# A change to a kernel

A Trainium2 kernel in raw Bass. Each change is traced through the code before it is run; then its result is given, and at the end why.

## The inputs

From the reference program:

~~~python
D_MODEL = 1024
BATCH = 1
SEQ = 512
DEPTH = 2
MEM_LEN = 256
D_FF = 2816
D_CONV = 512
CONV_WIDTH = 31
D_SGU = 512
SGU_GROUPS = 4
SGU_CHUNK = 128
SGU_GROUP_DIM = D_SGU // SGU_GROUPS
NSA_HEADS = 8
NSA_KV_GROUPS = 2
NSA_HEADS_PER_GROUP = NSA_HEADS // NSA_KV_GROUPS
NSA_HEAD_DIM = 64
CMP_LEN = 32
CMP_STRIDE = 16
SEL_BLOCK = 64
TOP_N = 16
WINDOW = 512
Q_BLOCK = 128
X_HEADS = 4
X_HEAD_DIM = 128
N_BRANCHES = 3
NEG_INF = -1e30
FORCE_SCORE = 1e4
EPS = 1e-6
COLS_CONV = 2 * D_CONV
COLS_SGU = 2 * D_SGU
COLS_Q = NSA_HEADS * NSA_HEAD_DIM
COLS_KV = 3 * 2 * NSA_KV_GROUPS * NSA_HEAD_DIM
COLS_NSA_GATE = NSA_HEADS * 3
COLS_MERGE = N_BRANCHES * D_MODEL
IN_COLS = COLS_CONV + COLS_SGU + COLS_Q + COLS_KV + COLS_NSA_GATE + COLS_MERGE
SPLITS = [COLS_CONV,
          COLS_CONV + COLS_SGU,
          COLS_CONV + COLS_SGU + COLS_Q,
          COLS_CONV + COLS_SGU + COLS_Q + COLS_KV,
          COLS_CONV + COLS_SGU + COLS_Q + COLS_KV + COLS_NSA_GATE]
~~~

The reference program's inputs, by name, type and shape:

~~~text
x: float32 [1, 512, 1024]
mem: float32 [1, 256, 1024]
norm_ffn1: float32 [2, 1024]
ffn1_wi: float32 [2, 1024, 5632]
ffn1_wo: float32 [2, 2816, 1024]
norm_mix: float32 [2, 1024]
w_in: float32 [2, 1024, 6424]
conv_w: float32 [2, 31, 512]
conv_b: float32 [2, 512]
conv_ln_g: float32 [2, 512]
conv_ln_b: float32 [2, 512]
conv_out: float32 [2, 512, 1024]
sgu_norm: float32 [2, 512]
sgu_ws: float32 [2, 4, 128, 128]
sgu_b: float32 [2, 4, 128]
sgu_out: float32 [2, 512, 1024]
nsa_q_norm: float32 [2, 64]
nsa_k_norm: float32 [2, 3, 64]
cmp_pe: float32 [2, 2, 32, 64]
cmp_w1: float32 [2, 2, 2048, 64]
cmp_w2: float32 [2, 2, 64, 64]
nsa_out: float32 [2, 512, 1024]
w_out: float32 [2, 1024, 1024]
norm_xattn: float32 [2, 1024]
mem_norm: float32 [2, 1024]
xq: float32 [2, 1024, 512]
xkv: float32 [2, 1024, 1024]
xq_norm: float32 [2, 128]
xk_norm: float32 [2, 128]
xo: float32 [2, 512, 1024]
norm_ffn2: float32 [2, 1024]
ffn2_wi: float32 [2, 1024, 5632]
ffn2_wo: float32 [2, 2816, 1024]
~~~

## The kernel

This version passes the check below. Parts that the changes do not touch are left out, as marked.

~~~python
from contextlib import ExitStack
import concourse.bass as bass
from concourse import mybir
F32 = mybir.dt.float32
F32R = mybir.dt.float32r
BF16 = mybir.dt.bfloat16
ALU = mybir.AluOpType
ACT = mybir.ActivationFunctionType
AX_X = mybir.AxisListType.X
P = 128
EPS = 1e-6
NEG = -1e30
def trunk(nc, x, mem, norm_ffn1, ffn1_wi, ffn1_wo, norm_mix, w_in, conv_w, conv_b, conv_ln_g,
# ... lines 14 to 16 left out
    _, T, D = x.shape
    L = norm_ffn1.shape[0]
    M = mem.shape[1]
    F = ffn1_wo.shape[1]
    CONV_W, DC = conv_w.shape[1:]
    GROUPS, CHUNK = sgu_b.shape[1:]
    DS = sgu_norm.shape[1]
    DH = nsa_q_norm.shape[1]
# ... lines 25 to 32 left out
    KD = D // P
    KB = DC // P
    TT = T // P
# ... lines 36 to 40 left out
    PAIRS = HEADS // KVG
# ... lines 42 to 51 left out
    U_NG = U_Q1 + 1
    U_QP2 = U_NG + 2
    U_G = U_QP2 + 2
    U_XKV = U_G + 48
# ... lines 56 to 62 stand in the diff
    with ctx:
        def sb(name, shape, dt=F32):
            return ctx.enter_context(nc.sbuf_tensor(name, shape, dt))
        raw = sb("raw", [P, 2, KD, P])
        wH = sb("wH", [P, 4, KD, P], F32R)
        wL = sb("wL", [P, 4, KD, P], F32R)
        xT = sb("xT", [P, KD, T])
        gxH = sb("gxH", [P, KD, T], F32R)
        gxL = sb("gxL", [P, KD, T], F32R)
        hH = sb("hH", [P, 8, T], F32R)
        hL = sb("hL", [P, 8, T], F32R)
        big = sb("big", [P, 8 * T])
        convb = sb("convb", [P, 4 * (T + CONV_W - 1) + 4 * T])
        qT = sb("qT", [P, 4, T])
# ... lines 77 to 99 left out
        ones = sb("ones", [P, P])
# ... lines 101 to 115 left out
        g8 = sb("g8", [P, PAIRS + 1])
        islope = sb("islope", [P, PAIRS])
        mst = sb("mst", [P, 2])
        NP_ROWS = 126
        NPAR = NP_ROWS + 4 * CONV_W
        pall = sb("pall", [P, L + 1, NPAR])
        par = sb("par", [P, NPAR])
# ... lines 123 to 133 left out
        xnat = big[:, :].rearrange("p (a d) -> p a d", a=TT)
        sil, sr, hb = tmp3[:, 0, :], tmp3[:, 1, :], tmp3[:, 2, :]
# ... lines 136 to 149 left out
        ctab = convb[:, 0:4 * P].rearrange("p (a c) -> p a c", a=4)
        G_F1, G_MIX, G_X, G_MEM, G_F2 = 0, 8, 16, 24, 32
# ... lines 152 to 155 left out
        pg = ctx.enter_context(nc.psum_tensor("pg", [P, 4, T], F32))
        pA = ctx.enter_context(nc.psum_tensor("pA", [P, 4, T], F32))
        pS, pT, pO = pA[:, 0:2, :], pA[:, 2, :], pA[:, 3, :]
# ... lines 159 to 164 left out
        def probs(s):
            w = T if s % 2 == 0 else T // 2
            at = 0 if s % 2 == 0 else 4 * T
# ... lines 168 to 199 left out
        NSC = len(SLOT)
        def gate_unit(n):
            return U_G + (n if n < 2 else 2 * n - 1)
# ... lines 203 to 209 stand in the diff
            return KD
        XSTEP = {key: n for n, key in enumerate(
            [("z", 0), ("z", 1), (0, 0), (0, 1), ("z", 2), (1, 0), (1, 1), ("z", 3),
# ... lines 213 to 216 left out
        def sig(name, per_layer, lead=0):
            rises[name] = (per_layer, lead)
            return ctx.enter_context(nc.semaphore(name))
        def risen(s, layer, n):
            per_layer, lead = rises[s.name]
            return layer * per_layer + (lead + n)
        landed = [sig(f"landed{i}", 32 * (U // 2)) for i in range(2)]
        split_h = sig("split_h", U)
        split_l = sig("split_l", U, 2)
        unit_mm = sig("unit_mm", U, 4)
        evac = sig("evac", U, 8)
# ... lines 228 to 248 left out
        ng_in = sig("ng_in", 1)
        ng_sig = sig("ng_sig", 1)
# ... lines 251 to 296 left out
        x_exp = sig("x_exp", 4)
        x_p = sig("x_p", 4)
# ... lines 299 to 310 stand in the diff
        fin_act = ctx.enter_context(nc.semaphore("fin_act"))
        fin_dve = ctx.enter_context(nc.semaphore("fin_dve"))
        FIN = (fin_act, fin_act, fin_act, fin_dve, fin_act, fin_dve, fin_act, fin_dve)
        def fin_count(n):
            return FIN[:n + 1].count(FIN[n])
        stored = ctx.enter_context(nc.semaphore("stored"))
        pconst = ctx.enter_context(nc.semaphore("pconst"))
        block = ctx.enter_context(nc.Block())
        BR = {"B": 4, "A": 0, "C": 4}
        CT = 0
        BRANCH = (1, 0, 2)
        @block.sync
# ... lines 323 to 332 stand in the diff
                s = u % 2
                sp.wait_ge(split_l, risen(split_l, l, u - 1 + 4 * i))
                half = kt // 2
                for h in (1, 0):
                    sp.dma_start(raw[:, s, h * half:(h + 1) * half, :], src(h, half))\
                        .then_inc(landed[s], 16)
            def cols_of(w, c0):
                def src(h, half):
                    return k_rows(w)[:, h * half:(h + 1) * half, c0:c0 + P]
                return src
            def at_col(w, c0, width=P):
                def src(h, half):
                    return k_rows(w)[:, h * half:(h + 1) * half, bass.ds(c0, width)]
                return src
            def small_loads(l):
                def load_small(dst, src):
                    sp.dma_start(dst, src).then_inc(small, 16)
# ... lines 350 to 376 left out
            with sp.Fori(0, L) as l:
# ... lines 378 to 385 left out
                def pair_cols(j):
                    def src(h, half):
                        return k_rows(win)[:, :, C_Q + (j + 4 * h) * DH:C_Q + (j + 4 * h + 1) * DH]
                    return src
                def pair_loads(u, j):
                    sp.wait_ge(split_l, risen(split_l, l, u - 1))
# ... lines 392 to 400 left out
                for i in range(2):
                    u = U_NG + i
                    sp.wait_ge(split_l, risen(split_l, l, u - 1))
# ... lines 404 to 415 left out
                for n in range(24):
# ... lines 417 to 419 left out
                    else:
                        sp.wait_ge(split_l, risen(split_l, l, u - 1))
                        for h in range(2):
                            half_rows = nsa_out[l][h * 4 * DH:(h + 1) * 4 * DH, m * P:(m + 1) * P]
                            sp.dma_start(raw[h * DH:(h + 1) * DH, u % 2, 0:4, :],
# ... lines 425 to 427 left out
                        gate(n + 2)
                    if n == 18:
# ... lines 430 to 450 stand in the diff
            pool.memset(tri[:, :], 1.0)
            pool.memset(valid[:, :], 1.0)
# ... lines 453 to 475 left out
                               base=-(CMP_LEN - 1), pattern=[[P, 4], [-CMP_STRIDE, NCMP]],
                               channel_multiplier=1)
# ... lines 478 to 484 stand in the diff
                pool.tensor_tensor(wL[:, s % 4, 0:n, :], raw[:, s % 2, 0:n, :],
                                   wH[:, s % 4, 0:n, :].bitcast(F32), ALU.subtract)\
                                       .then_inc(split_l, 1)
            def lows(l, first, last):
                with pool.Fori(0, (last - first) // 4) as i:
                    for s in range(4):
                        low(l, first + s, i)
            with pool.Fori(0, L) as l:
                lows(l, 0, U_KV)
                k, o, term = 0, cacc[:, CT, :], wsn[:, :, :].rearrange("p g t -> p (g t)")
                for u in range(U_KV, U_XKV):
# ... lines 496 to 498 left out
                    for _ in range(0 if u < U_KV + 2 else 1 if u < U_G else 2):
# ... lines 500 to 502 left out
                        if k == 0:
                            pool.tensor_scalar(o, cin[:, CT, 0:T], w, col(P_CB + CT), ALU.mult,
                                               ALU.add)
                        else:
                            pool.tensor_scalar(term, cin[:, CT, k:k + T], w, 0.0, ALU.mult,
                                               ALU.add)
                            pool.drain()
                            pool.tensor_tensor(o, o, term, ALU.add)
                        pool.drain()
                        k += 1
# ... lines 513 to 522 stand in the diff
            def unit(l, u, i, kt, rh, rl, n=T, before=None, between=None):
                s = u % 4
                pe.wait_ge(split_l, risen(split_l, l, u + 1 + 4 * i))
                pe.wait_ge(evac, risen(evac, l, u - 3 + 4 * i))
                o = pg[:, s, 0:n]
                for k in range(kt):
                    if before:
                        before(k)
                    mm(o, wH[:, s, k, :], rh(k), start=(k == 0), stop=False)
                    if between:
                        between()
                    mm(o, wH[:, s, k, :], rl(k), start=False, stop=False)
                    if between:
                        between()
                    last = mm(o, wL[:, s, k, :], rh(k), start=False, stop=(k == kt - 1))
                    if k == kt - 1:
                        last.then_inc(unit_mm, 1)
                    if between:
                        between()
            def stat(l, s, weights, n=T):
# ... lines 543 to 548 stand in the diff
                    pe.wait_ge(gx_l, risen(gx_l, l, KD * n + k + 1))
                return before
            def ffn(l, u, f, n_norm, s_norm):
                ft = 0
                for ch, n in enumerate(CH):
                    first = 0
# ... lines 555 to 562 stand in the diff
                        for c in range(4):
                            unit(l, u + c, i, KD, gH, gL)
                    u += 2 * n
                    def hid(k):
                        pe.wait_ge(hid_l, risen(hid_l, l, f * FT + ft + k + 1))
                    for m in range(KD):
                        unit(l, u + m, 0, n, lambda k: hH[:, k, :], lambda k: hL[:, k, :],
                             before=hid if m == 0 else None)
                    u += KD
                    ft += n
            def turn(dst, src, k=P):
                return pe.transpose(dst, src, ident[0:k, 0:k])
            pe.sem_inc(unit_mm, risen(unit_mm, 0, 0))
            pe.wait_ge(consts, 1)
            pe.wait_ge(pro_ld, 16 * TT)
            for k in range(KD):
                if k >= 4:
                    pe.wait_ge(pro_cp, k - 4 + 1)
# ... lines 581 to 589 stand in the diff
            last.then_inc(pro_tr, 1)
            with pe.Fori(0, L) as l:
                ffn(l, 0, 0, 0, 0)
                def v_rows(n):
                    pe.wait_ge(t_free, risen(t_free, l, n + 1))
                    pe.wait_ge(evac, risen(evac, l, U_KV + 4 + 2 * n))
                    for a in range(TT):
                        last = turn(pT[:, a * P:(a + 1) * P], tb[:, n, a * P:(a + 1) * P])
# ... lines 598 to 610 stand in the diff
                    last = turn(pT[:, g * P:(g + 1) * P], wsn[:, g, :])
                last.then_inc(ws_tr, 1)
                for j in range(3, 8):
                    unit(l, U_CONV + j, 0, KD, gH, gL)
                for j in range(4):
                    unit(l, U_KV + j, 0, KD, gH, gL)
                stat(l, 2, bdon)
# ... lines 618 to 667 left out
                def gates_turned():
                    pe.wait_ge(sg_cp, risen(sg_cp, l, 2))
                    pe.wait_ge(ng_sig, risen(ng_sig, l, 1))
# ... lines 671 to 723 left out
                def turned(s, g):
# ... lines 725 to 731 left out
                    for x, (b, k) in enumerate(groups(s)[g]):
                        for e in range(KVG):
                            at = slice((2 * x + e) * P, (2 * x + e + 1) * P)
# ... lines 735 to 739 left out
                def values(s, g):
# ... lines 741 to 751 left out
                    for x, (b, k) in enumerate(groups(s)[g]):
                        for e in range(KVG):
                            at = slice((2 * x + e) * P, (2 * x + e + 1) * P)
# ... lines 755 to 770 left out
                def branch(n, between=None):
# ... lines 772 to 777 left out
                    unit(l, branch_unit_of(n), 0, KB, lambda k: hH[:, BR[br] + k, :],
                         lambda k: hL[:, BR[br] + k, :], before=ready if n % 8 == 0 else None,
                         between=between)
# ... lines 781 to 807 left out
                def every(step, piece):
                    done = [0]
                    def between():
                        done[0] += 1
                        if done[0] % step == 0:
                            piece(done[0] // step - 1)
                    return between
                between = every(4, opening)
# ... lines 816 to 819 left out
                for i in range(1, NS + 1):
                    between = every(2, lambda p: attention(i, p))
                    branch(i - 1, between)
                    gate(i + 1, between)
                for n in range(NS, 24):
# ... lines 825 to 827 left out
                    if n == 21:
                        pe.wait_ge(mem_sc, risen(mem_sc, l, 1))
                        for i in range(4):
                            for k in range(2):
                                for a in range(2):
                                    at = (2 * k + a) * P
# ... lines 834 to 848 left out
                for h in range(8):
                    unit(l, U_XKV + h, 0, KD, lambda k: memH[:, k, :], lambda k: memL[:, k, :], n=M,
                         before=mem_ready if h == 0 else None)
# ... lines 852 to 882 left out
                def x_scores(h):
# ... lines 884 to 887 left out
                    pe.wait_ge(evac, risen(evac, l, U_XQ + h + 1))
# ... lines 889 to 919 left out
                for j in range(4):
                    unit(l, U_XQ + j, 0, KD, lambda k: xnorm_tile(hH, gxH, k),
# ... lines 922 to 940 stand in the diff
                x_turned(2, 0)
                x_turned(2, 1)
# ... lines 943 to 945 left out
                x_turned(3, 1)
                xo_part(2)
# ... lines 948 to 954 stand in the diff
                for hf in range(2):
                    n = 2 * a + hf
                    if n >= 4:
                        pe.wait_ge(FIN[n - 4], fin_count(n - 4))
                    for k in range(4):
                        last = turn(pg[:, n % 4, k * P:(k + 1) * P],
                                    xT[:, 4 * hf + k, a * P:(a + 1) * P])
                    last.then_inc(fin_tr, 1)
        @block.scalar
        def _(act):
            made = [0]
            def copy(o, i, **kw):
                return act.activation(o, i, ACT.Copy, **kw)
# ... lines 968 to 974 stand in the diff
                    assert made[0] == u + 3
                    made[0] += 1
# ... lines 977 to 985 stand in the diff
                    act.activation(sq[:, k % 2, :], xT[:, k, :], ACT.Square).then_inc(sq_done, 1)
                if u0 is None:
                    for k in range(KD):
# ... lines 989 to 995 stand in the diff
                        square(k)
                if late:
                    for k in range(KD):
                        square(k)
            def root(l, s, dst, scale, n=T):
                act.wait_ge(stat_mm, risen(stat_mm, l, mm_index(s) + 1))
                act.activation(dst[:, 0:n], pO[:, 0:n], ACT.Sqrt, bias=eps[:, 0:1],
                               scale=scale).then_inc(stat_rt, 1)
            def ffn(l, u, last_norm):
                for ch, n in enumerate(CH):
                    start = made[0]
                    with act.Fori(0, n // 2) as i:
                        for c in range(2):
                            ahead(l, u + 2 * c, i)
                            act.wait_ge(evac, risen(evac, l, u + 2 * c + 1 + 4 * i))
                            act.activation(sil, tb[:, 0, :], ACT.Silu).then_inc(silu, 1)
                            ahead(l, u + 2 * c + 1, i)
                            act.wait_ge(evac, risen(evac, l, u + 2 * c + 2 + 4 * i))
                            copy(hH[:, bass.ds(i * 2 + c, 1), :].rearrange("p a t -> p (a t)"),
                                 hb).then_inc(hid_h, 1)
# ... lines 1016 to 1023 left out
            for g, at in ((norm_ffn1, G_F1), (norm_mix, G_MIX), (norm_xattn, G_X),
# ... lines 1025 to 1028 left out
                act.dma_start(ctab[at:at + n, 0:L, :], g.rearrange("l (a b) -> a l b", b=P))\
                  .then_inc(pro_par, 16)
            for half in range(2):
                cols = slice(half * DH, (half + 1) * DH)
                for g, at in ((nsa_q_norm.rearrange("l (a c) -> a l c", a=1), P_NQ),
                              (nsa_k_norm.rearrange("l a c -> a l c"), P_NK),
                              (cmp_pe.rearrange("l i a c -> i a l c")[0], P_PE),
# ... lines 1036 to 1041 stand in the diff
            act.wait_ge(par_in, 1)
            norm(0, 0, G_F1, gx_tile, None)
            with act.Fori(0, L) as l:
# ... lines 1045 to 1047 left out
                ffn(l, 0, (1, G_MIX, gx_tile))
                def conv_gate(j):
                    act.wait_ge(evac, risen(evac, l, U_CONV + 2 * j + 2))
# ... lines 1051 to 1072 left out
                for j in range(8):
# ... lines 1074 to 1080 left out
                    act.wait_ge(evac, risen(evac, l, U_SGU + j + 1))
                    dst = vG[:, j, :] if j < 4 else uG[:, j - 4, :]
                    act.activation(dst, tb[:, j % 2, :], ACT.Gelu_apprx_tanh).then_inc(gelu, 1)
# ... lines 1084 to 1087 left out
                            act.wait_ge(vsq_mm, risen(vsq_mm, l, k - 1))
                        act.activation(sq[:, k % 2, :], vG[:, k, :], ACT.Square).then_inc(vsq, 1)
                ahead(l, U_Q1)
# ... lines 1091 to 1098 stand in the diff
                        act.wait_ge(sg_mm, risen(sg_mm, l, c - 1))
                    copy(sq[:, c % 2, :], pT).then_inc(sg_cp, 1)
                def merge_gate(n):
                    t = tb[:, n % 2, :]
                    act.wait_ge(evac, risen(evac, l, gate_unit(n) + 1))
                    act.activation(t, t, ACT.Tanh, scale=0.5).then_inc(mg_sig, 1)
# ... lines 1105 to 1127 left out
                def turned_out(s, g):
# ... lines 1129 to 1134 left out
                    copy(pt[0:rows, n % RING, 0:m], pT[0:rows, 0:m]).then_inc(st_out, 1)
                def pair_high(j):
                    if j == 0:
                        copy(hH[:, BR["C"], :], qT[:, 0, :]).then_inc(c_h, 1)
                        return
                    act.wait_ge(pv, risen(pv, l, GRP[last_group(TT * j + TT - 1)] + 1))
                    copy(hH[:, BR["C"] + j, :], pO).then_inc(c_h, 1)
# ... lines 1142 to 1147 stand in the diff
                v_out(2)
                exps_c(0)
                v_out(3)
                ahead(l, gate_unit(0))
                exps(0, 0)
                ahead(l, gate_unit(1))
                exps(0, 1)
                act.wait_ge(sg_out, risen(sg_out, l, TT))
                for k in range(KB):
                    copy(hH[:, BR["B"] + k, :], uG[:, k, :]).then_inc(br_h, 1)
                weighted(0)
                merge_gate(0)
                for i in range(1, NS + 1):
                    n = len(groups(i - 1))
                    if i == 5:
                        act.wait_ge(pv, risen(pv, l, GRP[last_group(3)] + 1))
                        copy(qT[:, 0, :], pO).then_inc(o_st, 1)
                        act.drain()
                    if i == 9:
                        act.wait_ge(unit_mm, risen(unit_mm, l, branch_unit_of(7) + 1))
# ... lines 1168 to 1208 left out
                def merged_high(m):
                    if m == 4:
                        act.wait_ge(unit_mm, risen(unit_mm, l, gate_unit(23) + 1))
                    act.wait_ge(m_in, risen(m_in, l, m + 1))
                    copy(merged_tile(hH, gxH, m), mrg[:, m, :]).then_inc(m_h, 1)
                for m in range(8):
# ... lines 1215 to 1223 left out
                    if m == 3:
# ... lines 1225 to 1229 left out
                        act.activation(mst[:, :], mst[:, :], ACT.Sqrt, bias=eps[:, 0:1],
                                       scale=1.0 / D).then_inc(mem_st, 1)
                    if m == 6:
                        act.wait_ge(unit_mm, risen(unit_mm, l, gate_unit(23) + 1))
                        for i in range(4):
                            act.wait_ge(mem_tr, risen(mem_tr, l, i + 1))
                            for k in range(2):
                                kk = 2 * i + k
                                last = copy(memH[:, kk, :], pA[:, i, k * M:(k + 1) * M],
                                            scale=col(G_MEM + kk))
# ... lines 1240 to 1251 left out
                def x_square(h):
                    act.wait_ge(evac, risen(evac, l, U_XQ + h + 1))
                    if h >= 2:
                        act.wait_ge(xst_mm, risen(xst_mm, l, XSTEP["z", h - 2] + 1))
                    act.activation(sq[:, h % 2, :], qT[:, h, :], ACT.Square).then_inc(x_sq, 1)
# ... lines 1257 to 1268 left out
                def x_turned_out(h, a):
# ... lines 1270 to 1272 left out
                    copy(xpt[:, a, :], pT).then_inc(xst_out, 1)
                def x_high(h):
                    act.wait_ge(xpv, risen(xpv, l, h + 1))
                    copy(hH[:, h, :], pO).then_inc(xo_h, 1)
# ... lines 1277 to 1301 left out
                x_high(2)
                x_turned_out(3, 0)
                x_turned_out(3, 1)
# ... lines 1305 to 1311 stand in the diff
            for n in range(2 * TT):
                if FIN[n] is fin_act:
                    a, hf = divmod(n, 2)
                    act.wait_ge(fin_tr, n + 1)
                    copy(xnat[:, a, hf * T:(hf + 1) * T], pg[:, n % 4, :]).then_inc(fin_act, 1)
        @block.vector
        def _(dve):
            TTt, TS, STT = dve.tensor_tensor, dve.tensor_scalar, dve.scalar_tensor_tensor
            def ready(l, u, i=0):
                dve.wait_ge(unit_mm, risen(unit_mm, l, u + 1 + 4 * i))
                return pg[:, u % 4, :]
            def scaled(dst, l, u, by=None):
                bank = ready(l, u)
                return TTt(dst, bank, rstd[:, :] if by is None else by, ALU.mult).then_inc(evac, 1)
# ... lines 1326 to 1331 left out
            def norm(l, n, dH, dL, gain, update, late=False):
                def low(k):
                    dve.wait_ge(gx_h, risen(gx_h, l, KD * n + k + 1))
                    STT(dL(k), xT[:, k, :], col(gain + k), dH(k).bitcast(F32),
                        ALU.mult, ALU.subtract).then_inc(gx_l, 1)
                def add(k):
                    if k:
                        dve.drain()
                    dve.wait_ge(sq_done, risen(sq_done, l, KD * n + k + 1))
                    if k == 0:
                        dve.tensor_copy(sacc[:, :], sq[:, 0, :]).then_inc(sq_used, 1)
                    else:
                        TTt(sacc[:, :], sacc[:, :], sq[:, k % 2, :], ALU.add).then_inc(sq_used, 1)
                if update:
                    for k in range(KD):
                        update(k)
                        if k >= 1:
                            low(k - 1)
                        if k >= 2 and not late:
                            add(k - 2)
                    low(KD - 1)
                    for k in range(0 if late else KD - 2, KD):
                        add(k)
                else:
                    for k in range(KD):
                        low(k)
                    for k in range(KD):
                        add(k)
                stat_given(None)
            def gx_high(k):
                return gxH[:, k, :]
            def gx_low(k):
                return gxL[:, k, :]
            def residual(l, u, by):
                def update(k):
                    bank = ready(l, u + k)
                    STT(xT[:, k, :], bank, by, xT[:, k, :], ALU.mult, ALU.add).then_inc(evac, 1)
                return update
            def ffn(l, u, f, last_norm):
                ft = 0
                for ch, n in enumerate(CH):
                    with dve.Fori(0, n // 2) as i:
                        for c in range(2):
                            hid = f * FT + ft + c + 1 + 2 * i
                            bank = ready(l, u + 2 * c, i)
                            TTt(tb[:, 0, :], bank, rstd[:, :], ALU.mult).then_inc(evac, 1)
# ... lines 1378 to 1381 left out
                            TTt(hb, bank, sr, ALU.mult).then_inc(evac, 1)
# ... lines 1383 to 1385 left out
                            TTt(hL[:, slot, :].rearrange(flat), hb,
                                hH[:, slot, :].rearrange(flat).bitcast(F32),
                                ALU.subtract).then_inc(hid_l, 1)
                    u += 2 * n
                    if ch == len(CH) - 1 and last_norm:
                        norm(l, *last_norm, residual(l, u, 0.5))
                    else:
                        for m in range(KD):
# ... lines 1394 to 1410 stand in the diff
                   ALU.mult)
            def par_of(n):
                dve.tensor_copy(par[:, :], pall[:, bass.ds(n, 1), :]
# ... lines 1414 to 1423 stand in the diff
                dve.tensor_copy(pall[:, l, NP_ROWS:NPAR],
                                pT[:, (L + l) * P:(L + l) * P + 4 * CONV_W])
            gains()
            dve.drain()
            with dve.Fori(0, L) as l:
                root_of(l, 0, rstd)
                ffn(l, 0, 0, (1, gx_high, gx_low, G_MIX))
                root_of(l, 1, rstd)
                def squares(src, n=T):
                    dve.drain()
                    TTt(sacc[:, 0:n], src, src, ALU.mult)
                    stat_given(None)
                def normed(l, s, x_, g, n=T):
                    root_of(l, s, rv, n)
                    return STT(x_, x_, g, rv[:, 0:n], ALU.mult, ALU.mult)
# ... lines 1439 to 1441 left out
                def conv(count, last_held=False):
                    while count and any(taps[j] < CONV_W for j in inputs):
                        for j in [j for j in inputs if taps[j] < CONV_W][:2]:
                            k = taps[j]
                            if not count:
                                continue
                            o = held.get(j, cacc[:, j, :])
                            if k == 0 and banks:
                                held[j] = banks.pop()
                            if j in held and (k == CONV_W - 1 or last_held):
                                banks.append(held.pop(j))
                            to = held.get(j, cacc[:, j, :])
                            w = col(P_CW + j * CONV_W + k)
                            if k == 0:
                                TS(to, cin[:, j, 0:T], w, col(P_CB + j), ALU.mult, ALU.add)
                            else:
                                STT(to, cin[:, j, k:k + T], w, o, ALU.mult, ALU.add)
                            taps[j] += 1
                            count -= 1
                        dve.drain()
                    if last_held:
                        assert not held
                        banks.clear()
# ... lines 1465 to 1489 left out
                for i in range(2):
                    src = kvc[:, i, :]
                    src = bass.AP(tensor=src.tensor, offset=src.offset,
# ... lines 1493 to 1560 left out
                def maxes_c(j):
# ... lines 1562 to 1565 left out
                    for e in range(KVG):
                        src = pS[:, e, 0:P].rearrange("p (c n) -> p c n", c=TT)
# ... lines 1568 to 1577 left out
                def weigh_c(j):
# ... lines 1579 to 1592 left out
                    TTt(t, t, w, ALU.mult).then_inc(c_in, 1)
# ... lines 1594 to 1607 left out
                def weigh(s):
# ... lines 1609 to 1615 left out
                    TTt(wv[:, s % 2, :, :], wv[:, s % 2, :, :], g, ALU.mult).then_inc(wt_in, 1)
# ... lines 1617 to 1624 left out
                def branch(n):
# ... lines 1626 to 1629 left out
                    STT(t, tb[:, n % 2, :], 1.0, bank, ALU.add, ALU.mult).then_inc(evac, 1)
# ... lines 1631 to 1636 left out
                def low(name, first, part=range(KB)):
                    src = uG if name == "B" else cacc
                    for k in part:
                        dve.wait_ge(br_h, risen(br_h, l, first + k + 1))
                        TTt(hL[:, BR[name] + k, :], src[:, k, :],
                            hH[:, BR[name] + k, :].bitcast(F32), ALU.subtract).then_inc(br_l, 1)
                def pair_low(j):
                    dve.wait_ge(c_h, risen(c_h, l, j + 1))
                    TTt(hL[:, BR["C"] + j, :], qT[:, 0, :] if j == 0 else pO,
                        hH[:, BR["C"] + j, :].bitcast(F32), ALU.subtract).then_inc(c_l, 1)
# ... lines 1647 to 1654 left out
                scaled(qT[:, 2, :], l, U_QP2)
                maxes(0, 0)
                mixed(1)
                scaled(qT[:, 3, :], l, U_QP2 + 1)
                mixed(2)
                maxes(0, 1)
                mixed(3)
# ... lines 1662 to 1672 stand in the diff
                        last = TS(sil, pT, -1.0 / DC, None, ALU.mult)
                    else:
                        last = TS(rv[:, :], pT, 1.0 / (DC if key == "var" else DH), EPS, ALU.mult,
                                  ALU.add)
                    last.then_inc(st_out, 1)
                def late_pair(j):
# ... lines 1679 to 1682 left out
                    dve.drain().then_inc(q_ok, 1)
# ... lines 1684 to 1691 left out
                for i in range(1, NS + 1):
# ... lines 1693 to 1737 left out
                    if i == 8:
                        low("A", 4, (2, 3))
                    if i == 1:
# ... lines 1741 to 1748 stand in the diff
                        TTt(sacc[:, :], cacc[:, 0, :], cacc[:, 1, :], ALU.add)
                        dve.drain()
                        for k in (2, 3):
                            TTt(sacc[:, :], sacc[:, :], cacc[:, k, :], ALU.add)
# ... lines 1753 to 1761 left out
                def merged_low(m):
                    dve.wait_ge(m_h, risen(m_h, l, m + 1))
                    TTt(merged_tile(hL, gxL, m), mrg[:, m, :],
                        merged_tile(hH, gxH, m).bitcast(F32), ALU.subtract).then_inc(m_l, 1)
# ... lines 1766 to 1791 left out
                for h in range(8):
                    bank = ready(l, U_XKV + h)
                    dst = kx[:, h, :] if h < 4 else tb[:, (h - 4) // 2,
                                                       ((h - 4) % 2) * M:((h - 4) % 2 + 1) * M]
                    dve.tensor_copy(dst, bank[:, 0:M]).then_inc(evac, 1)
# ... lines 1797 to 1812 left out
                dve.tensor_copy(vx[:, :, 2:4, :],
                                pT.rearrange("p (a h c) -> p a h c", a=2, h=2)).then_inc(xv_cp, 1)
                norm(l, 2, lambda k: xnorm_tile(hH, gxH, k), lambda k: xnorm_tile(hL, gxL, k), G_X,
                     residual(l, U_WO, 0.5))
                def x_query(h):
                    bank = ready(l, U_XQ + h)
                    dve.tensor_copy(qT[:, h, :], bank).then_inc(evac, 1)
# ... lines 1820 to 1828 left out
                def x_max(h):
# ... lines 1830 to 1837 left out
                    TTt(xb[:, h, :], xnm[:, h, :], xsc[:, h, :], ALU.mult).then_inc(x_b, 1)
# ... lines 1839 to 1847 left out
                def x_low(h):
                    dve.wait_ge(xo_h, risen(xo_h, l, h + 1))
                    TTt(hL[:, h, :], pO, hH[:, h, :].bitcast(F32), ALU.subtract).then_inc(xo_l, 1)
# ... lines 1851 to 1865 left out
                x_mean(3)
                x_max(3)
# ... lines 1868 to 1874 stand in the diff
                dve.drain()
            for n in range(2 * TT):
                if FIN[n] is fin_dve:
                    a, hf = divmod(n, 2)
                    dve.wait_ge(fin_tr, n + 1)
                    dve.tensor_copy(xnat[:, a, hf * T:(hf + 1) * T], pg[:, n % 4, :])\
# ... lines 1881 to 1902 left out
~~~

## The check

Each version is built for the chip and then run in the instruction-level simulator with its race detector on. The run must end, and the outputs must be finite and agree with the reference within bounds. A version can fail by a data race, a semaphore race, a deadlock, NaN or inf, wrong values, a read of memory that it has not written, or a refusal by the build. The simulator fills memory that was never written with NaN and refuses most reads of bytes that still belong to an earlier tile.

## Change 1, to the kernel above

~~~diff
--- before.py
+++ after.py
@@ -56,7 +56,7 @@
     U_WO = U_XKV + 8
     U_XQ = U_WO + 8
     U_XO = U_XQ + 4
-    U_F2 = U_XO + 8
+    U_F2 = U_XO + 4
     U = U_F2 + FFN
     assert U % 4 == 0
     ctx = ExitStack()
@@ -203,7 +203,7 @@
         def branch_unit_of(n):
             return U_G + (2 * n + 2 if n < 23 else 47)
         def rows_of(u):
-            if U_NG <= u < U_QP2 or U_XO <= u < U_F2:
+            if U_NG <= u < U_QP2:
                 return 4
             if U_G <= u < U_XKV and u in [branch_unit_of(n) for n in range(24)]:
                 return 4
@@ -299,12 +299,15 @@
         xpv = sig("xpv", 4)
         xo_h = sig("xo_h", 4)
         xo_l = sig("xo_l", 4)
+        xo_mm = sig("xo_mm", 4)
+        xo_ev = sig("xo_ev", 4)
         par_in = sig("par_in", 1)
         q_ok = sig("q_ok", PAIRS)
         xk_ok = sig("xk_ok", 2)
         consts = ctx.enter_context(nc.semaphore("consts"))
         pro_ld = ctx.enter_context(nc.semaphore("pro_ld"))
         pro_par = ctx.enter_context(nc.semaphore("pro_par"))
+        pro_cw = ctx.enter_context(nc.semaphore("pro_cw"))
         pro_tr = ctx.enter_context(nc.semaphore("pro_tr"))
         pro_cp = ctx.enter_context(nc.semaphore("pro_cp"))
         fin_tr = ctx.enter_context(nc.semaphore("fin_tr"))
@@ -323,10 +326,6 @@
         def _(sp):
             for a in range(TT):
                 sp.dma_start(xnat[:, a, :], x[0, a * P:(a + 1) * P, :]).then_inc(pro_ld, 16)
-            for j in range(4):
-                sp.dma_start(ctab[j * CONV_W:(j + 1) * CONV_W, L:2 * L, :],
-                             conv_w[:, :, j * P:(j + 1) * P].rearrange("l k c -> k l c"))\
-                  .then_inc(pro_par, 16)
             def k_rows(w):
                 return w.rearrange("(k p) c -> p k c", p=P)
             def unit(l, u, i, src, kt=KD):
@@ -430,21 +429,27 @@
                         sp.wait_ge(st_mm, risen(st_mm, l, NSTEP))
                         sp.dma_start(memn, mem[0].rearrange("(a p) d -> p a d", p=P))\
                             .then_inc(memld, 16)
-                for u0, w, n, kt in ((U_XKV, xkv[l], 8, KD), (U_WO, w_out[l], 8, KD),
-                                     (U_XQ, xq[l], 4, KD), (U_XO, xo[l], 8, 4)):
+                for u0, w, n in ((U_XKV, xkv[l], 8), (U_WO, w_out[l], 8), (U_XQ, xq[l], 4)):
                     with sp.Fori(0, n // 4) as i:
                         for c in range(4):
-                            unit(l, u0 + c, i, at_col(w, i * (4 * P) + c * P), kt)
+                            unit(l, u0 + c, i, at_col(w, i * (4 * P) + c * P))
+                def two_tiles(w, m):
+                    def src(h, half):
+                        return k_rows(w)[:, :, (m + h) * P:(m + h + 1) * P]
+                    return src
+                for c in range(4):
+                    unit(l, U_XO + c, 0, two_tiles(xo[l], 2 * c))
                 ffn(l, U_F2, wi2, wo2)
             for u in range(2):
                 unit(L, u, 0, cols_of(ffn1_wi[0], u * P))
-            for a in range(TT):
-                for n in (2 * a, 2 * a + 1):
-                    sp.wait_ge(FIN[n], fin_count(n))
-                sp.dma_start(out[0, a * P:(a + 1) * P, :], xnat[:, a, :]).then_inc(stored, 16)
-            sp.wait_ge(stored, 16 * TT)
+            for n in range(2 * TT):
+                a, cols = n // 2, slice(n % 2 * T, (n % 2 + 1) * T)
+                sp.wait_ge(FIN[n], fin_count(n))
+                sp.dma_start(out[0, a * P:(a + 1) * P, cols], xnat[:, a, cols]).then_inc(stored, 16)
+            sp.wait_ge(stored, 16 * 2 * TT)
         @block.gpsimd
         def _(pool):
+            pool.sem_inc(split_l, risen(split_l, 0, 0))
             pool.memset(ident[:, :], 0.0)
             pool.memset(ones[:, :], 1.0)
             pool.memset(bdon[:, :], 0.0)
@@ -478,7 +483,6 @@
             pool.affine_select(out=valid[:, 0:1], in_=valid[:, 0:1], compare_op=ALU.is_ge, fill=0.0,
                                base=-(CMP_LEN - 1), pattern=[[1, 1]], channel_multiplier=1)
             pool.drain().then_inc(consts, 1)
-            pool.sem_inc(split_l, risen(split_l, 0, 0))
             def low(l, s, i=0):
                 n = rows_of(s)
                 pool.wait_ge(split_h, risen(split_h, l, s + 1 + 4 * i))
@@ -513,10 +517,7 @@
                         if k == CONV_W:
                             pool.drain().then_inc(conv_in, 1)
                 assert k == CONV_W
-                lows(l, U_XKV, U_XO)
-                for u in range(U_XO, U_F2):
-                    low(l, u)
-                lows(l, U_F2, U)
+                lows(l, U_XKV, U)
         @block.tensor
         def _(pe):
             mm = pe.matmul
@@ -543,6 +544,13 @@
                 pe.wait_ge(stat_in, risen(stat_in, l, s + 1 if s < 6 else s))
                 mm(pO[:, 0:n], weights[:, :], sacc[:, 0:n], start=True, stop=True)\
                     .then_inc(stat_mm, 1)
+            def within(n, piece):
+                done = [0]
+                def between():
+                    done[0] += 1
+                    if done[0] == n:
+                        piece()
+                return between
             gH, gL = (lambda k: gxH[:, k, :]), (lambda k: gxL[:, k, :])
             def norm_ready(l, n):
                 def before(k):
@@ -555,8 +563,10 @@
                     if ch == 0:
                         for c in range(4):
                             unit(l, u + c, 0, KD, gH, gL,
-                                 before=norm_ready(l, n_norm) if c == 0 else None)
-                            if c == 1:
+                                 before=norm_ready(l, n_norm) if c == 0 else None,
+                                 between=within(14, lambda: stat(l, s_norm, ones))
+                                 if c == 1 and s_norm else None)
+                            if c == 1 and s_norm == 0:
                                 stat(l, s_norm, ones)
                         first = 1
                     with pe.Fori(first, n // 2) as i:
@@ -581,9 +591,12 @@
                 for a in range(TT):
                     last = turn(pg[:, k % 4, a * P:(a + 1) * P], xnat[:, a, k * P:(k + 1) * P])
                 last.then_inc(pro_tr, 1)
-            pe.wait_ge(pro_par, 16 * (11 + 8 + 4))
-            for l in range(L):
-                turn(pT[:, l * P:l * P + NP_ROWS], ctab[0:NP_ROWS, l, :], NP_ROWS)
+                if k == 5:
+                    pe.wait_ge(pro_par, 16 * (11 + 8))
+                    for l in range(L):
+                        last = turn(pT[:, l * P:l * P + NP_ROWS], ctab[0:NP_ROWS, l, :], NP_ROWS)
+                    last.then_inc(pro_tr, 1)
+            pe.wait_ge(pro_cw, 16 * 4)
             for l in range(L):
                 last = turn(pT[:, (2 + l) * P:(2 + l) * P + 4 * CONV_W],
                             ctab[0:4 * CONV_W, L + l, :], 4 * CONV_W)
@@ -598,13 +611,6 @@
                     last.then_inc(v_tr, 1)
                 unit(l, U_CONV, 0, KD, gH, gL, before=norm_ready(l, 1))
                 unit(l, U_CONV + 1, 0, KD, gH, gL)
-                def within(n, piece):
-                    done = [0]
-                    def between():
-                        done[0] += 1
-                        if done[0] == n:
-                            piece()
-                    return between
                 unit(l, U_CONV + 2, 0, KD, gH, gL, between=within(6, lambda: stat(l, 1, ones)))
                 pe.wait_ge(small, risen(small, l, 224))
                 for g in range(GROUPS):
@@ -922,19 +928,25 @@
                          lambda k: xnorm_tile(hL, gxL, k),
                          before=norm_ready(l, 2) if j == 0 else None,
                          between=every(3, lambda p: beside_queries(j, p)))
+                def xo_tile(m, ks):
+                    s, at = (U_XO + m // 2) % 4, m % 2 * 4
+                    o = pg[:, (U_XO + m) % 4, :]
+                    if ks[0] == 0:
+                        pe.wait_ge(split_l, risen(split_l, l, U_XO + m // 2 + 1))
+                        if m < 4:
+                            pe.wait_ge(evac, risen(evac, l, U_XO + m - 3))
+                        else:
+                            pe.wait_ge(xo_ev, risen(xo_ev, l, m - 3))
+                    for k in ks:
+                        mm(o, wH[:, s, at + k, :], hH[:, k, :], start=(k == 0), stop=False)
+                        mm(o, wH[:, s, at + k, :], hL[:, k, :], start=False, stop=False)
+                        last = mm(o, wL[:, s, at + k, :], hH[:, k, :], start=False, stop=(k == 3))
+                        if k == 3:
+                            last.then_inc(xo_mm if m < 4 else unit_mm, 1)
                 def xo_part(k):
                     pe.wait_ge(xo_l, risen(xo_l, l, k + 1))
                     for m in range(4):
-                        s = (U_XO + m) % 4
-                        if k == 0:
-                            pe.wait_ge(split_l, risen(split_l, l, U_XO + m + 1))
-                            pe.wait_ge(evac, risen(evac, l, U_XO + m - 3))
-                        mm(pg[:, s, :], wH[:, s, k, :], hH[:, k, :], start=(k == 0), stop=False)
-                        mm(pg[:, s, :], wH[:, s, k, :], hL[:, k, :], start=False, stop=False)
-                        last = mm(pg[:, s, :], wL[:, s, k, :], hH[:, k, :], start=False,
-                                  stop=(k == 3))
-                        if k == 3:
-                            last.then_inc(unit_mm, 1)
+                        xo_tile(m, (k,))
                 xo_part(0)
                 x_norms(3)
                 x_scores(3)
@@ -948,7 +960,7 @@
                 x_values(3)
                 xo_part(3)
                 for m in range(4, 8):
-                    unit(l, U_XO + m, 0, 4, lambda k: hH[:, k, :], lambda k: hL[:, k, :])
+                    xo_tile(m, range(4))
                 ffn(l, U_F2, 1, 3, 15)
             pe.wait_ge(evac, risen(evac, L, 0))
             for a in range(TT):
@@ -968,7 +980,12 @@
             def split(l, u, i=0):
                 s, n = u % 2, rows_of(u)
                 act.wait_ge(landed[s], risen(landed[s], l, 32 * (u // 2 + 1) + 64 * i))
-                act.wait_ge(unit_mm, risen(unit_mm, l, u - 3 + 4 * i))
+                if u in (U_F2, U_F2 + 1):
+                    act.wait_ge(xo_mm, risen(xo_mm, l, 2 * (u - U_F2) + 2))
+                elif u == U_F2 + 2:
+                    act.wait_ge(unit_mm, risen(unit_mm, l, U_XO + 2))
+                else:
+                    act.wait_ge(unit_mm, risen(unit_mm, l, u - 3 + 4 * i))
                 copy(wH[:, u % 4, 0:n, :], raw[:, s, 0:n, :]).then_inc(split_h, 1)
             def ahead(l, u, i=0):
                 if u + 3 < U + 2:
@@ -977,9 +994,16 @@
                     split(l, u + 3, i)
             def gx_tile(k):
                 return gxH[:, k, :]
-            def norm(l, n, gain, dst, u0, given=0, late=False):
+            def norm(l, n, gain, dst, u0, late=False):
                 def high(k):
-                    act.wait_ge(evac, risen(evac, l, k + 1 - KD if u0 is None else u0 + k + 1))
+                    if u0 == U_XO and k < 4:
+                        act.wait_ge(xo_ev, risen(xo_ev, l, k + 1))
+                    elif u0 == U_XO:
+                        act.wait_ge(evac, risen(evac, l, u0 + k - 3))
+                    elif u0 is None:
+                        act.wait_ge(pro_cp, k + 1)
+                    else:
+                        act.wait_ge(evac, risen(evac, l, u0 + k + 1))
                     copy(dst(k), xT[:, k, :], scale=col(gain + k)).then_inc(gx_h, 1)
                 def square(k):
                     act.wait_ge(sq_used, risen(sq_used, l, KD * n + k - 1))
@@ -989,7 +1013,10 @@
                         high(k)
                 for k in range(KD):
                     if u0 is not None:
-                        if k >= given:
+                        if u0 == U_XO:
+                            if k == 6:
+                                ahead(l, U_XO + 3)
+                        else:
                             ahead(l, u0 + k)
                         high(k)
                     if not late:
@@ -1036,6 +1063,10 @@
                               (cmp_pe.rearrange("l i a c -> i a l c")[1], P_PE + CMP_LEN)):
                     n = g.shape[0]
                     act.dma_start(ctab[at:at + n, 0:L, cols], g).then_inc(pro_par, 16)
+            for j in range(4):
+                act.dma_start(ctab[j * CONV_W:(j + 1) * CONV_W, L:2 * L, :],
+                              conv_w[:, :, j * P:(j + 1) * P].rearrange("l k c -> k l c"))\
+                   .then_inc(pro_cw, 16)
             act.wait_ge(consts, 1)
             split(0, 0)
             split(0, 1)
@@ -1091,8 +1122,6 @@
                 ahead(l, U_NG)
                 ahead(l, U_NG + 1)
                 root(l, 7, rv, 1.0 / DH)
-                act.wait_ge(ng_in, risen(ng_in, l, 1))
-                act.activation(hb, sr, ACT.Tanh, scale=0.5).then_inc(ng_sig, 1)
                 def v_out(c):
                     act.wait_ge(sg_tr, risen(sg_tr, l, c + 1))
                     if c >= 2:
@@ -1142,6 +1171,8 @@
                 def conv_high(k):
                     copy(hH[:, BR["A"] + k, :], cacc[:, k, :]).then_inc(br_h, 1)
                 v_out(0)
+                act.wait_ge(ng_in, risen(ng_in, l, 1))
+                act.activation(hb, sr, ACT.Tanh, scale=0.5).then_inc(ng_sig, 1)
                 ahead(l, U_QP2)
                 v_out(1)
                 ahead(l, U_QP2 + 1)
@@ -1305,7 +1336,7 @@
                 x_high(3)
                 ahead(l, U_XO + 1)
                 ahead(l, U_XO + 2)
-                norm(l, 3, G_F2, gx_tile, U_XO, 3, True)
+                norm(l, 3, G_F2, gx_tile, U_XO, True)
                 root(l, 15, rstd, 1.0 / D)
                 act.wait_ge(par_in, risen(par_in, l, 2))
                 ffn(l, U_F2, (4, G_F1, gx_tile))
@@ -1394,17 +1425,19 @@
                             residual(l, u, 0.5)(m)
                     u += KD
                     ft += n
-            for k in range(KD):
-                dve.wait_ge(pro_tr, k + 1)
-                dve.tensor_copy(xT[:, k, :], pg[:, k % 4, :]).then_inc(pro_cp, 1)
             for j in range(PAIRS):
                 for e in range(KVG):
                     dve.memset(islope[e * DH:(e + 1) * DH, j:j + 1],
                                float(DH) ** -0.5 / slope[j + 4 * e])
             dve.memset(pall[:, L, :], 0.0)
-            dve.drain().then_inc(evac, risen(evac, 0, 0))
             dve.sem_inc(sq_used, risen(sq_used, 0, 0))
             dve.wait_ge(consts, 1)
+            for k in range(KD):
+                dve.wait_ge(pro_tr, k + 1 if k < 6 else k + 2)
+                if k == 6:
+                    dve.tensor_copy(par[:, 0:NP_ROWS], pT[:, 0:NP_ROWS]).then_inc(par_in, 1)
+                dve.tensor_copy(xT[:, k, :], pg[:, k % 4, :]).then_inc(pro_cp, 1)
+            dve.drain().then_inc(evac, risen(evac, 0, 0))
             def gains():
                 TS(g8[:, 0:PAIRS], islope[:, :], col(P_NQ), None, ALU.mult)
                 TS(g8[:, PAIRS:PAIRS + 1], col(P_XQ), col(P_XK), float(XDH) ** -0.5, ALU.mult,
@@ -1414,10 +1447,8 @@
                                 .rearrange("p a c -> p (a c)")).then_inc(par_in, 1)
                 dve.drain()
                 gains()
-            dve.wait_ge(pro_tr, KD + 1)
-            dve.tensor_copy(par[:, 0:NP_ROWS], pT[:, 0:NP_ROWS]).then_inc(par_in, 1)
-            dve.drain()
             norm(0, 0, gx_high, gx_low, G_F1, None)
+            dve.wait_ge(pro_tr, KD + 2)
             dve.tensor_copy(par[:, NP_ROWS:NPAR], pT[:, L * P:L * P + 4 * CONV_W])
             for l in range(1, L):
                 dve.tensor_copy(pall[:, l, 0:NP_ROWS], pT[:, l * P:l * P + NP_ROWS])
@@ -1662,11 +1693,11 @@
                 dve.drain()
                 weigh(0)
                 low("B", 0)
-                normed(l, 7, qT[:, 1, :], g8[:, 1:2])
-                dve.drain().then_inc(q_ok, 1)
                 dve.wait_ge(gelu, risen(gelu, l, 8))
                 gate(0)
                 weigh_c(0)
+                normed(l, 7, qT[:, 1, :], g8[:, 1:2])
+                dve.drain().then_inc(q_ok, 1)
                 def middle_out(key):
                     dve.wait_ge(st_mm, risen(st_mm, l, STEP[key] + 1))
                     if key == "mean":
@@ -1741,8 +1772,9 @@
                         squares(qT[:, 2, :])
                         conv(4)
                     if i == 2:
+                        conv(4)
+                    if i == 4:
                         late_pair(2)
-                        conv(3)
                     if i == 3:
                         conv(KB * CONV_W)
                         dve.wait_ge(conv_in, risen(conv_in, l, 1))
@@ -1868,7 +1900,14 @@
                 x_weigh(3)
                 x_low(2)
                 x_low(3)
-                norm(l, 3, gx_high, gx_low, G_F2, residual(l, U_XO, 1.0), True)
+                def xo_update(k):
+                    if k < 4:
+                        dve.wait_ge(xo_mm, risen(xo_mm, l, k + 1))
+                    else:
+                        dve.wait_ge(unit_mm, risen(unit_mm, l, U_XO + k - 3))
+                    TTt(xT[:, k, :], pg[:, (U_XO + k) % 4, :], xT[:, k, :], ALU.add)\
+                        .then_inc(xo_ev if k < 4 else evac, 1)
+                norm(l, 3, gx_high, gx_low, G_F2, xo_update, True)
                 root_of(l, 15, rstd)
                 par_of(l + 1)
                 ffn(l, U_F2, 1, (4, gx_high, gx_low, G_F1))
~~~

### Trace

1. Hunks in order.
- `U_F2 = U_XO + 4`: four xo units per layer; U shrinks by 4.
- `rows_of`: xo units now split all 8 rows.
- New semaphores `xo_mm`, `xo_ev` (4 per layer), `pro_cw`.
- conv_w loads leave SP; xo loaded by `two_tiles`; output stored in 8 halves.
- Pool: `split_l` lead moved first; `lows(l, U_XKV, U)`.
- PE: `within` moved; `stat` inside unit 1; parameter turns at k == 5; `xo_tile`.
- ACT: `split` waits, `norm`, conv_w DMAs on `pro_cw`, `ng_sig` Tanh after `v_out(0)`.
- DVE: prologue reordered, `normed(7)` later, `late_pair(2)` at i == 4, `xo_update`.

2. xo layout. `kt = 8`, `half = 4`: h writes `raw[:, s, 4h:4h+4, :]` from `k_rows(w)[:, :, (m+h)*P:...]`; xo has 512 rows, so [128, 4, 128]. Unit c holds tiles 2c, 2c+1. `xo_tile(m)` reads slot `(U_XO + m//2) % 4`, rows `m%2*4 + k`: m=5 gives unit 2, rows 4..7, tile 5. Two DMAs per unit keep `landed` at 32. Layout agrees.

3. Counts, with X = U_XO, F2 = X+4. `unit_mm` stands at X after the queries; tiles 0..3 raise `xo_mm` to 1..4, tiles 4..7 raise `unit_mm` to X+1..X+4. DVE k=4 waits `unit_mm` X+1, k=7 X+4; `evac` ends at X+4. ACT `high(4)` waits `evac` X+1, `high(0)` `xo_ev` 1. PE tile 4 reuses tile 0's bank after `xo_ev` 1; tile 7 after 4. Unit F2 (bank X%4, tile 4's) waits `evac` F2-3 = X+1, tile 4's evacuation. Per-layer totals equal U.

4. Can a split overwrite weights still in use? Slot X serves tiles 0, 1: `split(F2)` waits `xo_mm` 2. Slot X+1 serves tiles 2, 3: waits 4. Slot X+2 serves tiles 4, 5: waits `unit_mm` X+2. Slot X+3 serves tiles 6, 7: `split(F2+3)` waits F2 = X+4. All four are covered. Inside the `Fori` of `ffn`, `ahead(u..u+3)` passes static units F2+3..F2+6, never the special cases. Pool's `wL` write follows `split_h`.

5. Cycle over the xo phase? `ahead(X)`, by the `made` assertion and the old `given = 3`, precedes `x_high(3)`; those lines are left out. It splits X+3. `xo_part(0)` needs only `split_l` X+1, X+2. `ahead(X+1)` waits `xo_mm` 2, given in `xo_part(3)`, which needs `xo_l` 4, hence `x_high(3)`, issued before. `ahead(X+2)` likewise. Tile 6 needs `split_l` X+4, from `ahead(X)`. `ahead(X+3)` at k == 6 needs tile 5, which needs only DVE's `xo_ev` 2; `xo_update(1)` precedes `low(0)`. SP's load of F2+2 needs `split_l` F2+1, from `ahead(X+1)`. No cycle. Pool: U − U_XKV stays a multiple of 4 (24 + FFN; the old `lows(U_F2, U)` demanded it of FFN).

6. Prologue `pro_tr`: k=0..5 give 1..6, parameter turns 7, k=6, 7 give 8, 9, conv turns 10. DVE waits k+1 for k<6, 8 at k=6, 9 at k=7, `KD + 2` = 10. All PE, in order. `pro_par` is now 11+8 DMAs, waited in full; `pro_cw` 64 in full. ACT issues these DMAs without prior waits in the printed lines. ACT's `high(k)` waits `pro_cp` k+1. PE k=6 needs `pro_cp` 3, k=7 needs 4. Counts hold.

7. Bank pT in the prologue. DVE at k == 6 runs `tensor_copy(par[:, 0:NP_ROWS], pT[:, 0:NP_ROWS]).then_inc(par_in, 1)` after `pro_tr` 8. PE, after k=7 (its last wait `pro_cp` 4), runs `pe.wait_ge(pro_cw, 64)` and turns into `pT[:, (2+l)*P : ... + 124]`, columns 256..379 and 384..507. `pT = pA[:, 2, :]` is 512 fp32, one bank. Is DVE's read of columns 0..125 ordered with these writes? PE's waits are `pro_cp` 4, raised by the copy of k=3, before the `par` copy, and `pro_cw`, raised by DMAs. DVE's wait 8 precedes those turns. Before the change DVE waited `pro_tr` KD+1, after all four turns; that wait is removed for this read. Nothing orders the pair. The bytes are disjoint, but the Trainium skill, "PSUM — Partial Sum Buffer", states that a TensorE write and a VectorE read in one bank and quadrant collide even at disjoint columns, and that guarding goes by bank. All 128 partitions are involved on both sides. In time, PE finishes k=6, turns k=7 (four transposes), then writes pT, just as DVE, released by count 8, reads pT. This is an unordered same-bank access.

8. `par` read by DVE's prologue `norm` and `gains()`: `dve.drain().then_inc(evac, ...)` follows the copy. ACT waits `par_in` 1. The first `ffn` `stat(l, 0)` writes pO, another bank. The later pT reads follow count 10. Closed by those lines.

9. `split_l` lead of 2 moved to Pool's start: SP's wait `u − 1` for units 0, 1 passes earlier; `raw` has no earlier user shown. Real increments still need `split_h`, after `consts`. The counts are unchanged.

10. `stat` within F2 unit 1 at matmul 14 of 24: it writes pO, outside pg's accumulating bank. It waits `stat_in`, from DVE's late adds, which need ACT squares; these follow `high(7)` and `ahead(X+3)`, none depending on unit F2+1. Splits F2, F2+1 were issued earlier. Same dependency as before, slightly earlier. For layer 1, `s_norm == 0` keeps the old path.

11. Tanh moved after `v_out(0)`: writes `hb`, reads `sr`; its reader waits `ng_sig`. `v_out(0)` waits `sg_tr` 1; `gates_turned` waits `sg_cp` 2, so it lies later on PE. `normed(7)` later delays `q_ok` 2 and the read of `rv`; `late_pair(2)` moves to i == 4. The waiters on `q_ok` and the other writers of `rv` in that loop are left out, so these cannot be decided.

12. Final stores: each half waits its `FIN[n]`, writes disjoint columns; `stored` totals 128.

13. Weighing. The xo rework closes on its counts and slot waits. The one fault shown by the printed lines is step 7: DVE reading bank pT while PE's conv-weight transposes write it with no semaphore between, in the prologue and so met first. A detector working by bytes alone would miss it, and the reorderings of step 11 remain undecided. The forecast is a PSUM bank conflict reported as a data race.

Verdict before the run: it fails with a data race (chance of passing: 35 in 100).

### Result

The version failed with a data race.

~~~text
PsumBankConflict: PSUM bank conflict (core 0): DVE READ(pA) and the earlier PE WRITE(pA) both use PSUM bank 6, partitions 0-31, and nothing orders them: the earlier instruction is PE instruction #36 and engine DVE is only synchronized with PE instructions through #30.
Prior Instruction I-2736 :  PE Matmult out=[dt.float32@pA_set+1408:[[2048, 128], [1, 124]]] in=[dt.float32@ident_set:[[128, 124], [1, 124]], dt.float32@convb_set+384:[[4216, 124], [1, 128]]] start_tensor_calc=True stop_tensor_calc=True is_transpose=True tile_size=(128, 128) tile_position=(0, 0)  update:S[pro_tr]++1
Current Instruction I-12156 : DVE TensorCopy wait:S[pro_tr]>=8 out=[dt.float32@par_set:[[250, 128], [1, 126]]] in=[dt.float32@pA_set+1024:[[2048, 128], [1, 126]]]  update:S[par_in]++1
~~~

## Trying a fix

Step 7 found this. Its conv turns include PE #36 at `pA_set+1408`, pT column 384. DVE's `par` copy reads from `pA_set+1024` after `pro_tr` 8, which is transpose #30. Both use bank 6. PE must wait for that copy, and `par_in` 1 marks its completion.

~~~diff
--- before.py
+++ after.py
@@ -598,4 +598,5 @@
                     last.then_inc(pro_tr, 1)
             pe.wait_ge(pro_cw, 16 * 4)
+            pe.wait_ge(par_in, 1)
             for l in range(L):
                 last = turn(pT[:, (2 + l) * P:(2 + l) * P + 4 * CONV_W],
~~~

The conv turns now follow DVE's read of pT, and the remaining reads of that bank already wait for `pro_tr` 10. The copy needs only `pro_tr` 8, which PE raises before the new wait, so no cycle arises. Later `par_in` increments come from DVE in order. The xo counts close. The remaining risk is the moved Tanh, `normed(l, 7, ...)` and `late_pair(2)`, whose neighbours are left out; a pass is more likely than not. Chance of passing: 77 in 100.

The patched version passed the check.

The run confirms that `pe.wait_ge(par_in, 1)` orders the conv turns behind the `par` copy; the patched version was not run on a chip. It cures the fault, and gives up only the overlap of those turns with the copy. "PE must wait for that copy" is too strong: holding DVE's copy until `pro_tr` `KD + 2` would order the pair too. The forecast rightly called its view of left-out lines a risk.

## Why change 1 failed

The Trainium skill, "PSUM — Partial Sum Buffer", decides the case: a TensorE write and a VectorE read in one bank and quadrant need ordering even at disjoint columns. That page reports error status 1004 and wrong read data on trn2, so on a chip the copy could read wrong values whenever the two accesses overlap in time (not run). Before the change, `dve.wait_ge(pro_tr, KD + 1)` held the read until all four pT turns had finished.

The trace in hindsight. Step 7 decided it, the removed `KD + 1` wait included. One sentence of step 10 is false: `s_norm == 0` does not pick out layer 1. It holds for `ffn(l, 0, 0, 0, 0)`, the first FFN of every layer, while `ffn(l, U_F2, 1, 3, 15)` takes the new path in every layer. This has no bearing on the fault. Step 5 rested on left-out lines for the place of `ahead(X)`, and step 9 on unprinted users of `raw`. Step 11 left the `q_ok` waiters and `rv` writers undecided; the patched version keeps those reorderings and the xo rework unchanged, so the simulator accepts them, while their behaviour on a chip is not run. The doubt in step 13 about a detector "working by bytes alone" is settled: the message checks by bank and partitions. The trace named no second fault.

To carry over. When a PSUM access is moved or its wait is weakened, list the other engines' reads and writes in the same bank and 32-partition quadrant, disjoint columns included, and check that semaphores order each one with it.
